# A change to a kernel

A Trainium2 kernel in raw Bass. Each change is traced through the code before it is run; then its result is given, and at the end why.

## The inputs

From the reference program:

~~~python
D_MODEL = 1024
BATCH = 1
SEQ = 256
DEPTH = 2
HEAD_DIM = 64
N_SB = 6
N_DSA = 6
N_IDX = 8
IDX_DIM = 64
TOPK_MAX = 256
N_HG = 4
HG_DK = 128
HG_DV = 64
D_FF = 4 * D_MODEL
ROPE_THETA = 500000.0
ROT_DIM = HEAD_DIM // 4
Q_BLOCK = 128
HG_CHUNK = 64
EPS = 1e-6
F_MIN = 1e-12
NEG = -1e30
W_SB = N_SB * HEAD_DIM
W_DSA = N_DSA * HEAD_DIM
W_HF = N_HG * HG_DK
W_HV = N_HG * HG_DV
IDX_SCALE = (IDX_DIM * N_IDX) ** -0.5
SPLITS = (W_SB, W_SB, W_SB,
          W_DSA, HEAD_DIM, HEAD_DIM,
          N_IDX * IDX_DIM, IDX_DIM, N_IDX,
          W_HF, W_HF, W_HV, W_HV,
          D_MODEL, D_MODEL, D_MODEL)
D_IN = sum(SPLITS)
N_MIXERS = 2
N_HY_LAYERS = (DEPTH + 1) // 2
N_AT_LAYERS = DEPTH // 2
D_MIX = D_MODEL
MEM_LEN = 256
MEM_HEADS = 4
D_MEM = MEM_HEADS * HEAD_DIM
D_MAIN = D_MIX - D_MEM
N_Q_HEADS = D_MAIN // HEAD_DIM
N_KV_HEADS = 4
GQA_GROUP = N_Q_HEADS // N_KV_HEADS
GRID_W = 64
ROPE_THETA_2 = 10000.0
ROPE_AXIS_DIM = HEAD_DIM // 2
HY_ORDER = 2
HY_SHORT = 3
def setup_inputs(seed=0):
    out = dict(first_inputs(seed))
    for name, value in second_inputs(seed + 1).items():
        if name != "x":
            out[name + "_2"] = value
    return out
def setup_inputs(seed=0):
    import zlib
    import numpy as np
    out = dict(_drawn_inputs(seed))
    spreads = {}
    factors = {'qn_dsa': 8.0,
     'kn_dsa': 8.0,
     'hgrn_lb': 3.936,
     'hgrn_onorm': 5.246,
     'ffn_norm_g_2': 3.47,
     'mem_norm_g_2': 8.0,
     'final_norm_g_2': 2.868,
     'hy_filt_b1_2': 5.543,
     'hy_filt_b2_2': 7.032,
     'hy_filt_freq_2': 8.0,
     'at_q_norm_g_2': 8.0,
     'at_k_norm_g_2': 8.0}
    for name, (base, spread) in spreads.items():
        noise = np.random.default_rng([zlib.crc32(name.encode()), seed]).standard_normal(out[name].shape)
        drawn = base * np.exp(spread * noise) if base else spread * noise
        out[name] = __import__('jax').numpy.asarray(drawn.astype(out[name].dtype))
    for name, factor in factors.items():
        out[name] = (out[name] * factor).astype(out[name].dtype)
    return out
~~~

## The kernel

This version passes the check below. Parts that the changes do not touch are left out, as marked.

~~~python
import math
from contextlib import ExitStack, contextmanager
import numpy as np
import concourse.bass as bass
from concourse import mybir
F32 = mybir.dt.float32
I32 = mybir.dt.int32
ALU = mybir.AluOpType
ACT = mybir.ActivationFunctionType
AX = mybir.AxisListType.X
P = 128
T = 256
NT = T // P
D = 1024
ND = D // P
DEPTH = 2
HD = 64
EPS = 1e-6
NEG = -1e30
# ... lines 20 to 24 left out
D_FF = 4 * D
# ... lines 26 to 34 left out
D_IN = C_GATE + 3 * D
# ... lines 36 to 38 left out
D_MAIN = 768
NM = D_MAIN // P
N_QH, N_KV, N_MEM = 12, 4, 4
N_EXP = 16
CAP = 2 * T // N_EXP
E_FF = 768
N_FEAT = 33
FILT = 64
# ... lines 47 to 52 stand in the diff
    def __init__(self, prog, name, start=0):
        self.prog, self.name, self.count = prog, name, start
        self.sem = prog.nc.alloc_semaphore(name)
        prog.counters.append(self)
    def mark(self):
        return Mark(self, self.count, self.prog.loop)
class Mark:
    def __init__(self, counter, count, loop):
        self.counter, self.count, self.loop = counter, count, loop
    def value(self):
        loop = self.loop
        if loop is None:
            return self.count
        per = loop.per.get(self.counter.name, 0)
        if loop.closed:
            return self.count + (loop.n - 1) * per
# ... lines 69 to 72 left out
class Engine:
    def __init__(self, prog, eng, name):
        self.prog, self.eng, self.name = prog, eng, name
        self.sig = Counter(prog, "s_" + name)
        self.seen = {}
    def __call__(self, *marks):
        for m in marks:
            if m is None:
                continue
            key = m.counter.name
# ... lines 83 to 88 left out
            self.eng.wait_ge(m.counter.sem, m.value())
        return self.eng
    def done(self, inst, counter=None):
        s = counter or self.sig
        inst.then_inc(s.sem, 1)
        s.count += 1
        return s.mark()
# ... lines 96 to 98 left out
class Program:
    def __init__(self, nc, per_iteration):
# ... lines 101 to 103 left out
        self.act = Engine(self, nc.scalar, "act")
        self.dve = Engine(self, nc.vector, "dve")
        self.pool = Engine(self, nc.gpsimd, "pool")
        self.sp = Engine(self, nc.sync, "sp")
# ... lines 108 to 116 stand in the diff
    def meet(self):
        marks = [e.sig.mark() for e in self.engines] + [self.used.mark()]
        for e in self.engines:
            e(*[m for m in marks if m.count])
        self.free_marks = [[] for _ in range(4)]
    @contextmanager
    def loop_of(self, name, n):
        loop = Loop(name, n, self.per_iteration.get(name, {}))
        start = {s.name: s.count for s in self.counters}
# ... lines 126 to 131 left out
        gave = {s.name: s.count - start.get(s.name, 0) for s in self.counters}
# ... lines 133 to 137 left out
        for s in self.counters:
            s.count += (n - 1) * gave.get(s.name, 0)
        self.units_used += (n - 1) * gave.get("used", 0)
    def dma(self, engine, name, pairs, *after):
        s = Counter(self, f"in_{name}")
        engine(*after)
        for to, of in pairs:
            engine.eng.dma_start(to, of).then_inc(s.sem, 16)
# ... lines 146 to 161 stand in the diff
        return i, self.psum[:, i, :, :]
    def give(self, i, *marks):
        self.free_marks[i] = list(marks)
        self.free_order.append(i)
class Kernel:
    def __init__(self, nc, per_iteration, ins, consts, out, probe=None):
        self.nc, self.ins, self.c, self.out = nc, ins, consts, out
        self.prog = Program(nc, per_iteration)
        p = self.prog
        self.PE, self.A, self.V, self.G = p.pe, p.act, p.dve, p.pool
        self.probes = probe
        self.room, self.names, self.fillers = ExitStack(), {}, []
    def probe(self, name, ap, *after):
        if self.probes is not None:
            o = self.nc.dram_tensor("dbg_" + name, tuple(ap.shape), F32, kind="ExternalOutput").ap()
            self.probes.append("dbg_" + name)
            m = self.prog.dma(self.G, "dbg_" + name, [(o, ap)], *after)
            self.G(m)
    def sb(self, name, shape, dt=F32):
        self.names[name] = self.names.get(name, 0) + 1
        name += f"_{self.names[name]}" if self.names[name] > 1 else ""
        return self.room.enter_context(self.nc.sbuf_tensor(name, shape, dt))
    def flat(self, t):
        return t[:, :, :].rearrange("p a b -> p (a b)")
# ... lines 186 to 192 left out
    def rstd(self, ss, n, out, after):
        V, A = self.V, self.A
        V(after)
        m = V.done(V.eng.tensor_scalar(out, ss, 1.0 / n, EPS, ALU.mult, ALU.add))
        A(m)
        m = A.done(A.eng.activation(out, out, ACT.Sqrt))
        V(m)
# ... lines 200 to 216 stand in the diff
        marks = []
        for c in range(0, ND, 4):
            i, ps = p.take()
            for k in range(4):
                for tt in range(NT):
                    o = ps[:, k // 2, (k % 2) * T + tt * P:(k % 2) * T + tt * P + P]
                    last = PE.eng.transpose(o, xn[:, tt, (c + k) * P:(c + k + 1) * P], self.ident[:, :])
            m = PE.done(last)
            A(m)
            V(m)
            for k in range(4):
                o, s = xT[:, c + k, :], ps[:, k // 2, (k % 2) * T:(k % 2) * T + T]
                g = gain[:, c + k:c + k + 1]
                if k // 2:
                    a = A.done(A.eng.activation(o, s, ACT.Copy, scale=g))
                else:
                    v = V.done(V.eng.tensor_scalar(o, s, g, None, ALU.mult))
            p.give(i, a, v)
            marks = [a, v]
        return marks
    def fill(self, n=1):
        for _ in range(n):
# ... lines 239 to 244 left out
    def project_T(self, src, xT, cols, evacuate):
        PE, p = self.PE, self.prog
        u = self.unit(src, ND, cols)
        n = cols // P
        i, ps = p.take()
# ... lines 250 to 255 left out
        flat = ps.rearrange("p a (b t) -> p (a b) t", t=T)[:, 0:n, :]
        p.give(i, *evacuate(n, flat, m))
    def project(self, src, xT, cols, evacuate):
        PE, p = self.PE, self.prog
        u = self.unit(src, ND, cols)
        i, ps = p.take()
        for tt in range(NT):
# ... lines 263 to 266 left out
        p.give(i, *evacuate(ps[:, :, 0:cols], m))
    def copy_to(self, dst, engine=None, scale=None):
        at = [0]
        def evacuate(n, ps, m):
            o = dst[:, at[0]:at[0] + n, :]
            at[0] += n
            return [self.copy(o, ps, m, engine, scale)]
        return evacuate
    def copy(self, o, i, m, engine=None, scale=None):
        engine = engine or self.A
        engine(m)
        if engine is self.A:
            r = engine.done(engine.eng.activation(o, i, ACT.Copy, scale=1.0 if scale is None else scale))
        elif scale is None:
            r = engine.done(engine.eng.tensor_copy(o, i))
        else:
# ... lines 283 to 318 stand in the diff
        p, c, ins, sb = self.prog, self.c, self.ins, self.sb
        PE, A, V, G = self.PE, self.A, self.V, self.G
        self.ident = sb("ident", [P, P])
        self.x = sb("x", [P, NT, D])
        self.xT = sb("xT", [P, ND, T])
        self.xn = sb("xn", [P, NT, D])
        self.ss = sb("ss", [P, 32])
        self.rs = sb("rs", [P, 32])
        m_x = p.dma(A, "x", [(self.x[:, :, :], ins["x"][0].rearrange("(a p) d -> p a d", p=P))])
        self.m_ident = p.dma(A, "ident", [(self.ident[:, :], c["ident"])])
        rows, at = [], 0
        self.col = {}
        for name in ("norm_mix", "norm_mlp", "hgrn_lb", "mix_norm_g_2", "ffn_norm_g_2", "mem_norm_g_2"):
            a = ins[name]
            n = math.prod(a.shape) // P
            flat = a.rearrange("a (b p) -> (a b) p", p=P) if len(a.shape) == 2 else a.rearrange("(b p) -> b p", p=P)
# ... lines 335 to 344 left out
        i, ps = p.take()
# ... lines 346 to 353 left out
        self.m_x = m_x
    def gains(self, name, l=0):
        at = self.col[name] + l * ND
        return self.par[:, 0, at:at + ND]
    def block1_memory(self):
        sb, p, c, A, G = self.sb, self.prog, self.c, self.A, self.G
        self.gate = sb("gate", [P, 4 * ND, T])
        self.mixT = sb("mixT", [P, ND, T])
# ... lines 362 to 369 left out
        self.work = sb("work", [P, NT, T])
        self.top8 = sb("top8", [P, NT, 8])
# ... lines 372 to 381 left out
        self.ones = sb("ones", [P, T])
# ... lines 383 to 392 left out
        V = self.V
# ... lines 394 to 404 left out
        at = self.col["hgrn_lb"]
# ... lines 406 to 426 left out
    def layer_vectors(self, l):
        p, V, G, ins = self.prog, self.V, self.G, self.ins
# ... lines 429 to 439 left out
    def held_back(self, t, *marks):
        G = self.G
# ... lines 442 to 444 left out
        PE, A, V, p = self.PE, self.A, self.V, self.prog
        PE(self.m_sqk)
        i, ps = p.take()
# ... lines 448 to 457 left out
        for f, src, kw in ((ACT.Abs, z, {}), (ACT.Exp, e, {"scale": -1.0}), (ACT.Ln, e, {"bias": 1.0})):
# ... lines 459 to 461 left out
        V.done(V.eng.scalar_tensor_tensor(out=e, in0=z, scalar=0.0, in1=e, op0=ALU.max, op1=ALU.add))
# ... lines 463 to 468 left out
    def sb_weights(self, c):
        PE, A, G = self.PE, self.A, self.G
        i, ps, e, m = self.sb_state[c]
# ... lines 472 to 488 left out
        PE, p = self.PE, self.prog
        e, m = self.sb_state[c]
        PE(m, self.m_sv)
        i, ps = p.take()
# ... lines 493 to 506 left out
        PE, V, G, p = self.PE, self.V, self.G, self.prog
# ... lines 508 to 531 left out
    def dsa_rows(self):
        V, G = self.V, self.G
# ... lines 534 to 544 left out
        for tt in range(NT):
            V.done(V.eng.tensor_tensor(qk[:, tt], qk[:, tt], r[:, tt].unsqueeze(2).broadcast_to((P, 7, HD)), ALU.mult))
        V(V.last)
        for tt in range(NT):
# ... lines 549 to 555 left out
        for tt in range(NT):
# ... lines 557 to 568 left out
        for tt in range(NT):
# ... lines 570 to 573 left out
    def dsa_turn(self):
        PE, p, d = self.PE, self.prog, self.dsa
        PE(self.m_rows)
        dup = self.dup
        def src(j, tt):
# ... lines 579 to 583 left out
        order = [4, 5, 6, 7, 8, 0, 1, 2, 3]
        for g in range(0, 9, 4):
# ... lines 586 to 592 left out
            flat = ps.rearrange("p a (b t) -> p (a b) t", t=T)
# ... lines 594 to 603 left out
    def dsa_index(self, tt):
        PE, A, V, G, p = self.PE, self.A, self.V, self.G, self.prog
# ... lines 606 to 608 left out
        hs = 4 if tt else 8
        first = True
        for h0 in range(0, N_IDX, hs):
# ... lines 612 to 624 left out
            for j in range(h0, h0 + hs):
# ... lines 626 to 633 left out
                first = False
# ... lines 635 to 638 left out
    def dsa_select(self):
        V = self.V
# ... lines 641 to 645 left out
        for r in range(K_TOP // 8):
            src = self.score if r == 0 else self.work
            for tt in range(NT):
                if r:
                    V.eng.wait_ge(step, n_step - 1)
                V.eng.max(out=self.top8[:, tt, :], in_=src[:, tt, 0:(tt + 1) * P]).then_inc(step, 1)
                n_step += 1
            for tt in range(NT):
                n = (tt + 1) * P
                V.eng.wait_ge(step, n_step - 1)
                V.eng.match_replace(out=self.work[:, tt, 0:n], in_to_replace=self.top8[:, tt, :],
                                    in_values=src[:, tt, 0:n], imm_value=TINY).then_inc(step, 1)
                n_step += 1
        V.eng.wait_ge(step, n_step)
        for tt in range(NT):
# ... lines 661 to 669 left out
        PE, A, V, p = self.PE, self.A, self.V, self.prog
# ... lines 671 to 717 left out
        i, ps = p.take()
# ... lines 719 to 732 left out
        A, V = self.A, self.V
# ... lines 734 to 748 left out
        A, V = self.A, self.V
# ... lines 750 to 765 left out
        PE, V, p = self.PE, self.V, self.prog
# ... lines 767 to 789 left out
        PE, V, p = self.PE, self.V, self.prog
# ... lines 791 to 837 left out
        PE, A, V, p = self.PE, self.A, self.V, self.prog
        self.fill()
        PE(self.m_att, self.m_hvg)
        i, ps = p.take()
        for tt in range(NT):
# ... lines 843 to 864 left out
        i, ps = p.take()
# ... lines 866 to 872 left out
    def mlp(self, l, ds):
        A, V, G, p, ins = self.A, self.V, self.G, self.prog, self.ins
        xn = self.normed_rows(self.x, self.xn, *self.m_xs)
        ready = self.turned(self.xn, self.xT, self.gcur[:, ND:], *xn)
        self.PE(*ready)
        hid, at = self.gate, [0]
        self.hid_marks = []
        def evacuate(n, ps, m):
            o = hid[:, at[0]:at[0] + n, :]
            at[0] += n
# ... lines 883 to 885 left out
            self.hid_marks.append(V.done(V.eng.tensor_tensor(o, o, o, ALU.mult)))
            return [m]
        w = ins["w_up"][ds(l, 1), :, :].rearrange("a d n -> (a d) n")
        for c in range(0, D_FF, 384):
# ... lines 890 to 896 stand in the diff
        self.gatebuf = self.big2[:, :, :]
        self.hg_oT = self.skT[:, 0:2, :]
# ... lines 899 to 904 stand in the diff
            self.sb_state, self.sb_free = {}, [None, None]
            self.hw_free = [None, None]
            self.m_sc = [None] * NT
# ... lines 908 to 910 left out
            xn = self.normed_rows(self.x, self.xn)
            V(self.m_cur)
            A(self.m_cur)
            ready = self.turned(self.xn, self.xT, self.gcur[:, 0:ND], *xn)
            PE(*ready)
            w = ins["w_in"][ds(l, 1), :, :].rearrange("a d n -> (a d) n")
            xT = self.xT
            self.project_T(w[:, C_SQ:C_SQ + 384], xT, 384, self.copy_to(self.sqT, scale=HD ** -0.5))
            self.project_T(w[:, C_SK:C_SK + 384], xT, 384, self.copy_to(self.skT))
# ... lines 920 to 941 left out
            at = [0]
# ... lines 943 to 984 left out
            br = {n: ins[n][ds(l, 1), :, :].rearrange("a d n -> (a d) n") for n in ("w_br_sb", "w_br_dsa", "w_br_hgrn", "w_out")}
# ... lines 986 to 988 left out
            self.fillers[4:4] = [
                lambda: self.project(w[:, C_HI:C_HI + 256], xT, 256, evac(self.hvg[:, :, 0:256])),
                lambda: self.project(w[:, C_HI + 256:C_HI + 512], xT, 256, silu_hg)]
# ... lines 992 to 999 left out
            self.hg_small()
            m_hg = self.hg_out()
            self.fill(len(self.fillers))
# ... lines 1003 to 1009 stand in the diff
        G, V, PE = self.G, self.V, self.PE
        self.mkT = sb("mkT", [P, DEPTH, 2, T])
        self.mv = sb("mv", [P, DEPTH, NT, N_MEM * HD])
        self.router = sb("router", [P, DEPTH, ND, N_EXP])
        self.iota = sb("iota", [P, CAP])
        self.mainT = sb("mainT", [P, ND, T])
        self.cqT = sb("cqT", [P, 2, T])
        self.prob = self.flat(self.xn).rearrange("p (k h t) -> p k h t", k=2, h=4)
        self.probT = self.flat(self.xT).rearrange("p (k a h q) -> p k a h q", k=2, a=NT, h=4)
        self.st = sb("st", [P, 64])
        pairs = [(self.router[:, i], ins["router_w_2"][i].rearrange("(c p) e -> p c e", p=P)) for i in range(DEPTH)]
        self.m_c2 = p.dma(G, "consts2", pairs + [(self.iota[:, :], c["iota"])])
        self.att_free = [None, None]
    def memory_units(self):
        units = []
# ... lines 1025 to 1030 left out
    def attend_scores(self, k, tt, qT, kT, scale):
        PE, A, V, p = self.PE, self.A, self.V, self.prog
        i, ps = p.take()
# ... lines 1034 to 1044 left out
        for q in range(4):
            m = A.done(A.eng.activation(pr[:, q, :], ps[:, q // 2, (q % 2) * T:(q % 2 + 1) * T], ACT.Exp,
                                        scale=scale, bias=mx[:, q:q + 1], accum_out=sm[:, q:q + 1]))
# ... lines 1048 to 1052 left out
    def attend_values(self, k, tt, v, oT, m):
        PE, A, V, p = self.PE, self.A, self.V, self.prog
        pr, pt = self.prob[:, k], self.probT[:, k]
        PE(m)
        i, ps = p.take()
# ... lines 1058 to 1062 left out
        ma = self.copy(pt[:, 0].rearrange("p h q -> p (h q)"), ps[:, 0, :], m, A)
        mv = self.copy(pt[:, 1].rearrange("p h q -> p (h q)"), ps[:, 1, :], m, V)
        p.give(i, ma, mv)
        PE(ma, mv)
        i, ps = p.take()
# ... lines 1068 to 1100 left out
        A, V = self.A, self.V
# ... lines 1102 to 1117 left out
    def hyena_filters(self):
        p, ins, c, sb = self.prog, self.ins, self.c, self.sb
        PE, A, V, G = self.PE, self.A, self.V, self.G
        with self.scope():
# ... lines 1122 to 1127 left out
            hs = sb("hs", [P, NT, NC2])
            hd = sb("hd", [P, NT, NC2])
            h1, h2 = self.cqT[0:FILT, 0, :], self.cqT[0:FILT, 1, :]
            tmp = self.mainT[0:FILT, 6, :]
            ones = self.mainT[:, 7, 0:P]
# ... lines 1133 to 1136 left out
            skip = self.spec_i0[0:1, :]
            m_mem = p.dma(p.sp, "mem", [(mem[:, :, :], ins["mem_2"][0].rearrange("(a p) d -> p a d", p=P))], G.last)
            m = p.dma(p.sp, "filt", [
# ... lines 1140 to 1142 left out
                + [(vec[:, k:k + 1], ins[n].rearrange("a f -> f a")) for k, n in
                   enumerate(("hy_filt_b1_2", "hy_filt_b2_2", "hy_filt_freq_2"))])
            m_ones = V.done(V.eng.memset(ones, 1.0))
            A(m_mem)
            V(m_mem)
            xn = self.normed_rows(mem, self.xn)
            A(*xn)
            PE(*self.turned(self.xn, self.xT, self.gains("mem_norm_g_2"), *xn))
# ... lines 1151 to 1153 left out
            for w, src, b, dst in ((w1, featsT[:, :], 0, h1), (w2, h1, 1, h2)):
                i, ps = p.take()
                m = PE.done(PE.eng.matmul(ps[0:FILT, 0, 0:T], w[:, :], src, start=True, stop=True))
                m = self.sine(ps[0:FILT, 0, 0:T], vec[:, b:b + 1], vec[:, 2:3], dst, tmp, m)
                p.give(i, m)
# ... lines 1159 to 1164 stand in the diff
                    for tt in range(NT):
                        i, ps = p.take()
                        for d in range(2):
                            at = (2 * o + d) * D_MAIN + q * 384
                            last = PE.eng.matmul(ps[:, d, 0:384], h2[:, tt * P:(tt + 1) * P], w3[:, at:at + 384],
                                                 start=True, stop=True)
                        m = PE.done(last)
                        V(m, m_taps)
# ... lines 1173 to 1181 left out
                    for n in range(4):
                        last = PE.eng.matmul(ps[:, 0, 0:384], ones, mag[:, n // 2, n % 2, :], start=n == 0, stop=n == 3)
                    m = m_mag = PE.done(last)
                    V(m)
                    m = V.done(V.eng.tensor_scalar(rn, ps[:, 0, 0:384], 1e-6, None, ALU.add))
                    p.give(i, m)
                    V(m)
                    V.done(V.eng.reciprocal(rn, rn))
                    V.done(V.eng.tensor_tensor(hs[:, :, blk], taps[:, :, 0, :], taps[:, :, 1, :], ALU.add))
                    m_taps = V.done(V.eng.tensor_tensor(hd[:, :, blk], taps[:, :, 0, :], taps[:, :, 1, :], ALU.subtract))
                    V(m_taps)
# ... lines 1193 to 1204 stand in the diff
                            last = PE.eng.matmul(ps[:, b, 0:384], self.dft[:, tt, fc * P:(fc + 1) * P],
# ... lines 1206 to 1213 stand in the diff
            for q in range(0, 4, 2):
                i, ps = p.take()
                for b in range(2):
                    for tt in range(NT):
                        last = PE.eng.matmul(ps[0:1, b, 0:384], self.dft[:, tt, T:T + 1],
                                             hs[:, tt, (q + b) * 384:(q + b + 1) * 384], start=tt == 0, stop=tt == 1)
# ... lines 1220 to 1224 left out
    def spectrum(self, z, zf, m):
        PE, A, V, p = self.PE, self.A, self.V, self.prog
        PE(*m)
        marks = []
        for fc in range(4):
# ... lines 1230 to 1239 left out
    def filtered(self, o, zf, pf, tmp, marks):
        V, G = self.V, self.G
        V(*marks)
        G(*marks, V.last)
        done = []
        for b in range(2):
            c = slice(b * 384, (b + 1) * 384)
            k = slice(o * D_MAIN + b * 384, o * D_MAIN + (b + 1) * 384)
            sp = self.spec
# ... lines 1249 to 1258 left out
            done.append(V.done(V.eng.tensor_tensor(pf[1][:, :, c], pf[1][:, :, c], tmp[:, :, c], ALU.add)))
        return done
    def hyena(self):
        p, ins, sb = self.prog, self.ins, self.sb
        PE, A, V, G = self.PE, self.A, self.V, self.G
        NU = 3 * NM
        with self.scope():
# ... lines 1266 to 1269 left out
            self.m_dft = p.dma(G, "dft", [(self.dft[:, :, :], self.c["dft"]), (self.idft[:, :, :], self.c["idft"])])
            self.hyena_filters()
            uT = sb("uT", [P, NU, T + 2])
            ucT = sb("ucT", [P, NU, T])
# ... lines 1274 to 1283 stand in the diff
            def streams(c0):
                def f(n, ps, m):
                    m = self.copy(uT[:, c0:c0 + n, 1:T + 1], ps, m, A)
                    V(m)
# ... lines 1288 to 1290 left out
                    for j in (1, 2):
                        for k in range(c0, c0 + n):
                            V(V.last)
                            uc_marks[k] = V.done(V.eng.scalar_tensor_tensor(
                                out=ucT[:, k, :], in0=uT[:, k, j:j + T], scalar=sw[:, j * NU + k:j * NU + k + 1],
                                in1=ucT[:, k, :], op0=ALU.mult, op1=ALU.add))
                    return [m]
                return f
            order = [12, 15, 0, 3, 6, 9]
# ... lines 1300 to 1324 left out
            for b in range(2):
# ... lines 1326 to 1336 left out
                xz.append(m)
            halves = self.filtered(1, zf, pf, tmp, self.spectrum(z, zf, xz))
            m_cross = self.attend(self.cross_jobs(0))
            for b in range(2):
                PE(halves[b])
                i, ps = p.take()
                for q in range(3):
                    for fc in range(4):
                        last = PE.eng.matmul(ps[:, q // 2, (q % 2) * T:(q % 2) * T + T],
                                             pf[fc // 2][:, fc % 2, (3 * b + q) * P:(3 * b + q + 1) * P],
                                             self.idft[:, fc, :], start=fc == 0, stop=fc == 3)
                m = PE.done(last)
                V(m)
                m = V.done(V.eng.tensor_tensor(self.mainT[:, 3 * b:3 * b + 3, :],
# ... lines 1351 to 1357 stand in the diff
        NH = N_QH + N_KV
        W = (NH + N_KV) * HD
        with self.scope():
            qkv = sb("qkv", [P, NT, W])
            gain = sb("gain", [P, 2, HD])
            cs = sb("cs", [P, NT, 2, 2, 16])
            tmp = sb("tmp3", [P, 4, 512])
            dup = sb("dup", [P, NT, N_KV, 2, HD])
            qT = sb("qT", [P, NM, T])
            kT = sb("kT", [P, N_KV, T])
            m_in = p.dma(G, "gqa", [
# ... lines 1369 to 1378 stand in the diff
                self.project(w[:, c:c + n], self.xT, n, lambda ps, m, c=c, n=n: [self.copy(qkv[:, :, c:c + n], ps, m)])
            m_qkv = self.m_copy
            self.project_T(w[:, W:W + 256], self.xT, 256, self.copy_to(self.cqT))
            PE(self.m_copy)
            m_cross = self.attend(self.cross_jobs(1))
            V(m_qkv, m_in)
            marks = []
            for tt in range(NT):
# ... lines 1387 to 1392 left out
                m = V.done(V.eng.tensor_reduce(self.st[:, 32:48], sq.rearrange("p (h e) -> p h e", e=HD), AX, ALU.add))
# ... lines 1394 to 1413 left out
            srcs = [lambda tt, c=c: qkv[:, tt, c * P:(c + 1) * P] for c in range(NM)]
            srcs += [lambda tt, c=c: dup[:, tt, c].rearrange("p a b -> p (a b)") for c in range(N_KV)]
            dst = [qT[:, c, :] for c in range(NM)] + [kT[:, c, :] for c in range(N_KV)]
            for g, n in ((0, 4), (4, 2), (6, 4)):
                i, ps = p.take()
                for q in range(n):
                    for tt in range(NT):
                        last = PE.eng.transpose(ps[:, q // 2, (q % 2) * T + tt * P:(q % 2) * T + tt * P + P], srcs[g + q](tt), self.ident[:, :])
                m = PE.done(last)
                o = qT[:, g:g + n, :] if g < NM else kT[:, g - NM:g - NM + n, :]
                m = self.copy(o, ps.rearrange("p a (b t) -> p (a b) t", t=T)[:, 0:n, :], m)
                p.give(i, m)
            PE(m)
            per = N_QH // N_KV
            jobs = [(tt, lambda h, g=g: qT[self.half(h), 2 * g + h // 2, :],
                     lambda h, g=g: kT[self.half(h), (4 * g + h) // per, :],
# ... lines 1430 to 1464 stand in the diff
                    last = PE.eng.matmul(ps[:, 0, tt * N_EXP:(tt + 1) * N_EXP], self.xT[:, d, tt * P:(tt + 1) * P],
                                         self.router[:, i, d, :], start=d == 0, stop=d == ND - 1)
            m = PE.done(last)
# ... lines 1468 to 1470 left out
            lg = ps[:, 0, 0:NT * N_EXP].rearrange("p (a e) -> p a e", a=NT)
            V.done(V.eng.tensor_reduce(s[:, 0:NT], lg, AX, ALU.max))
            V(V.last)
            m = V.done(V.eng.tensor_tensor(af, lg, s[:, 0:NT].unsqueeze(2).broadcast_to((P, NT, N_EXP)), ALU.subtract))
# ... lines 1475 to 1478 left out
            V.done(V.eng.tensor_reduce(s[:, 4:4 + NT], af, AX, ALU.add))
# ... lines 1480 to 1482 left out
            m = V.done(V.eng.tensor_tensor(af, af, s[:, 4:4 + NT].unsqueeze(2).broadcast_to((P, NT, N_EXP)), ALU.mult))
            PE(m)
            k, ps = p.take()
            for tt in range(NT):
# ... lines 1487 to 1506 stand in the diff
                last = PE.eng.transpose(ps[:, 0, tt * N_EXP:(tt + 1) * N_EXP], slot[:, tt * P:(tt + 1) * P], self.ident[0:N_EXP, 0:N_EXP])
            m = PE.done(last)
            V(m)
            m = V.done(V.eng.tensor_copy(slots[:, :, :], ps[:, 0, 0:NT * N_EXP].rearrange("p (a e) -> p a e", a=NT)))
            p.give(k, m)
            V(m, self.m_c2)
            for tt in range(NT):
                pk = pick[:, tt].rearrange("p (e r) -> p e r", r=CAP)
                V.done(V.eng.tensor_tensor(pk, slots[:, tt, :].unsqueeze(2).broadcast_to((P, N_EXP, CAP)),
                                           self.iota[:, :].unsqueeze(1).broadcast_to((P, N_EXP, CAP)), ALU.is_equal))
            V(V.last)
            for tt in range(NT):
                pk, sh = (t[:, tt].rearrange("p (e r) -> p e r", r=CAP) for t in (pick, share))
                m = V.done(V.eng.tensor_tensor(sh, pk, aff[:, tt, :].unsqueeze(2).broadcast_to((P, N_EXP, CAP)), ALU.mult))
            PE(m)
            k, ps = p.take()
            for g in range(NG):
                for tt in range(NT):
                    last = PE.eng.transpose(ps[:, g // 2, (g % 2) * T + tt * P:(g % 2) * T + tt * P + P],
                                            share[:, tt, g * P:(g + 1) * P], self.ident[:, :])
            m = PE.done(last)
            m = self.copy(shareT[:, :, :], ps.rearrange("p a (b t) -> p (a b) t", t=T), m)
            p.give(k, m)
# ... lines 1530 to 1535 stand in the diff
        V.done(V.eng.tensor_copy(pick_g[:, :, :], pick[:, :, ds(g * P, P)]))
        m_sh = V.done(V.eng.tensor_copy(share_g[:, :], shareT[:, ds(g, 1), :].rearrange("p a t -> p (a t)")))
        PE(m_sh)
        k, ps = p.take()
        for d in range(ND):
            for tt in range(NT):
                last = PE.eng.matmul(ps[:, d // 4, (d % 4) * P:(d % 4 + 1) * P], self.xn[:, tt, d * P:(d + 1) * P],
# ... lines 1543 to 1546 left out
        for d in range(ND):
            o, s, gn = xgT[:, d, :], ps[:, d // 4, (d % 4) * P:(d % 4 + 1) * P], gain[:, d:d + 1]
            if d < 4:
                a = A.done(A.eng.activation(o, s, ACT.Copy, scale=gn))
# ... lines 1551 to 1554 left out
        ky, py = p.take()
# ... lines 1556 to 1577 left out
        def down(e):
# ... lines 1579 to 1589 left out
            for r0 in range(0, NM, 3):
                u = self.unit(w[r0 * P:(r0 + 3) * P, :], 3, D)
# ... lines 1592 to 1596 left out
                m = PE.done(last, p.used)
# ... lines 1598 to 1601 left out
            up(e)
            down(e - 1)
        m = down(3)
        ma = self.copy(y[:, 0, :], py[:, 0, :], m, A)
# ... lines 1606 to 1611 stand in the diff
                last = PE.eng.matmul(ps[:, b, :], share_g[:, tt * P:(tt + 1) * P], y[:, b, :], start=True, stop=True)
            m = PE.done(last)
# ... lines 1614 to 1620 stand in the diff
        self.experts(0)
        self.gqa()
        self.experts(1)
    def finish(self):
        p, V, A = self.prog, self.V, self.A
# ... lines 1626 to 1634 stand in the diff
                m = V.done(V.eng.tensor_tensor(self.xn[:, tt, :], self.xn[:, tt, :], g[:, :], ALU.mult))
                self.prog.sp(m)
                self.nc.sync.dma_start(out[:, tt, :], self.xn[:, tt, :]).then_inc(stored.sem, 16)
                stored.count += 16
            self.prog.sp(stored.mark())
# ... lines 1640 to 1647 left out
def constants():
# ... lines 1649 to 1676 left out
    scale = np.full(2 * T, 2.0)
    scale[0] = scale[T] = 1.0
# ... lines 1679 to 1695 left out
def build(new_bass, arrays):
    per_iteration = {}
    for _ in range(2):
        nc = new_bass()
        aps = {n: nc.dram_tensor(n, a.shape, F32, kind="ExternalInput").ap() for n, a in arrays.items()}
        ins = {n[3:]: a for n, a in aps.items() if n.startswith("in_")}
# ... lines 1702 to 1713 left out
~~~

## The check

Each version is built for the chip and then run in the instruction-level simulator with its race detector on. The run must end, and the outputs must be finite and agree with the reference within bounds. A version can fail by a data race, a semaphore race, a deadlock, NaN or inf, wrong values, a read of memory that it has not written, or a refusal by the build. The simulator fills memory that was never written with NaN and refuses most reads of bytes that still belong to an earlier tile.

## Change 1, to the kernel above

~~~diff
--- before.py
+++ after.py
@@ -47,6 +47,7 @@
 ORD = 2
 NC2 = ORD * D_MAIN
 SLOTS = 6
+MORE = 6
 SLOT = 3072
 TINY = -3.0e38
 class Counter:
@@ -108,9 +109,10 @@
         self.engines = (self.pe, self.act, self.dve, self.pool)
         self.used = Counter(self, "used", SLOTS)
         nc.tensor.sem_inc(self.used.sem, SLOTS)
-        self.landed = [Counter(self, f"landed{i}") for i in range(SLOTS)]
+        self.landed = [Counter(self, f"landed{i}") for i in range(SLOTS + MORE)]
         self.ring = nc.alloc_sbuf_tensor("ring", [P, SLOTS, SLOT], F32)
-        self.units = self.units_used = 0
+        self.order = [(self.ring, i) for i in range(SLOTS)]
+        self.units_used = 0
         self.psum = nc.alloc_psum_tensor("psum", [P, 4, 2, 512], F32)
         self.free_marks = [[] for _ in range(4)]
         self.free_order = [0, 1, 2, 3]
@@ -146,16 +148,24 @@
             s.count += 16
         return s.mark()
     def unit(self, src, rows, cols):
-        slot = self.units % SLOTS
+        slot = self.order.pop(0)
+        self.order.append(slot)
+        ring, at = slot
         need = Mark(self.used, self.units_used + 1, self.loop)
         self.sp(need)
-        s = self.landed[slot]
-        view = self.ring[:, slot, 0:rows * cols].rearrange("p (c n) -> p c n", c=rows)
+        s = self.landed[at if ring is self.ring else SLOTS + at]
+        view = ring[:, at, 0:rows * cols].rearrange("p (c n) -> p c n", c=rows)
         self.nc.sync.dma_start(view, src.rearrange("(c p) n -> p c n", p=P)).then_inc(s.sem, 16)
         s.count += 16
-        self.units += 1
         self.units_used += 1
         return view, s.mark()
+    def grow(self, more):
+        self.pe.eng.sem_inc(self.used.sem, MORE)
+        self.used.count += MORE
+        self.order += [(more, i) for i in range(MORE)]
+    def shrink(self):
+        self.units_used += MORE
+        self.order = [s for s in self.order if s[0] is self.ring]
     def take(self):
         i = self.free_order.pop(0)
         self.pe(*self.free_marks[i])
@@ -200,17 +210,17 @@
         return V.done(V.eng.reciprocal(out, out))
     def normed_rows(self, x, xn, *after):
         V, A = self.V, self.A
-        A(*after)
-        V(*after)
-        for tt in range(NT):
+        after = after or [None] * NT
+        out = []
+        for tt, m in enumerate(after):
+            A(m)
+            V(m)
             m = A.done(A.eng.activation(xn[:, tt, :], x[:, tt, :], ACT.Square,
                                         accum_out=self.ss[:, tt:tt + 1]))
-        m = self.rstd(self.ss[:, 0:NT], D, self.rs[:, 0:NT], m)
-        A(m)
-        V(m)
-        ma = A.done(A.eng.activation(xn[:, 0, :], x[:, 0, :], ACT.Copy, scale=self.rs[:, 0:1]))
-        mv = V.done(V.eng.tensor_scalar(xn[:, 1, :], x[:, 1, :], self.rs[:, 1:2], None, ALU.mult))
-        return ma, mv
+            m = self.rstd(self.ss[:, tt:tt + 1], D, self.rs[:, tt:tt + 1], m)
+            V(m)
+            out.append(V.done(V.eng.tensor_scalar(xn[:, tt, :], x[:, tt, :], self.rs[:, tt:tt + 1], None, ALU.mult)))
+        return out
     def turned(self, xn, xT, gain, *after):
         PE, A, V, p = self.PE, self.A, self.V, self.prog
         PE(*after, self.m_ident)
@@ -283,36 +293,40 @@
             r = engine.done(engine.eng.tensor_scalar(o, i, scale, None, ALU.mult))
         self.m_copy = r
         return r
-    def accumulate(self, srcs, lhsT, x, after):
+    def accumulate(self, srcs, lhsT, x, ready):
         PE, V, p = self.PE, self.V, self.prog
-        PE(*after)
+        PE(*ready(0))
         i, pa = p.take()
         j, pb = p.take()
         pair = (pa, pb)
-        k, nk = 0, sum(r for _, r in srcs)
-        for src, rows in srcs:
+        for n, (src, at, rows) in enumerate(srcs):
+            PE(*(ready(n) if n else ()))
             u = self.unit(src, rows, D)
-            for r in range(rows):
-                for tt in range(NT):
-                    for h in range(2):
-                        last = PE.eng.matmul(pair[tt][:, h, :], lhsT[:, k, tt * P:(tt + 1) * P],
-                                             u[:, r, h * 512:(h + 1) * 512],
-                                             start=k == 0, stop=k == nk - 1)
-                k += 1
-            m = PE.done(last, p.used)
-        V(m)
+            end = n == len(srcs) - 1
+            steps = [(r, tt) for r in range(rows) for tt in range(NT)]
+            if end:
+                steps.sort(key=lambda s: s[1])
+            for r, tt in steps:
+                for h in range(2):
+                    last = PE.eng.matmul(pair[tt][:, h, :], lhsT[:, at + r, tt * P:(tt + 1) * P],
+                                         u[:, r, h * 512:(h + 1) * 512],
+                                         start=n == 0 and r == 0, stop=end and r == rows - 1)
+                if end and (r, tt) == (rows - 1, 0):
+                    m0 = PE.done(last)
+            m1 = PE.done(last, p.used)
         marks = []
-        for tt in range(NT):
+        for tt, m in ((0, m0), (1, m1)):
+            V(m)
             marks.append(V.done(V.eng.tensor_tensor(x[:, tt, :], x[:, tt, :],
                                                     pair[tt].rearrange("p a b -> p (a b)"), ALU.add)))
         p.give(i, marks[0])
         p.give(j, marks[1])
         return marks
-    def row_panels(self, w, n):
-        out, at = [], 0
+    def row_panels(self, w, n, first=0):
+        out, at = [], first
         while at < n:
             r = min(3, n - at)
-            out.append((w[at * P:(at + r) * P, :], r))
+            out.append((w[at * P:(at + r) * P, :], at, r))
             at += r
         return out
     def setup(self):
@@ -890,7 +904,8 @@
             n = min(384, D_FF - c)
             self.project_T(w[:, c:c + n], self.xT, n, evacuate)
         w = ins["w_down"][ds(l, 1), :, :].rearrange("a d n -> (a d) n")
-        self.m_xs = self.accumulate(self.row_panels(w, D_FF // P), hid, self.x, [self.hid_marks[-1]])
+        self.m_xs = self.accumulate(self.row_panels(w, D_FF // P), hid, self.x,
+                                    lambda n: [self.hid_marks[n]])
     def block1(self):
         p, ins, A, V, PE = self.prog, self.ins, self.A, self.V, self.PE
         self.block1_memory()
@@ -899,6 +914,7 @@
         self.dsa_oT = self.sqT[:, :, :]
         A(self.m_x)
         V(self.m_x)
+        p.sp(self.m_x)
         ds = bass.ds
         self.topk_step = p.nc.alloc_semaphore("topk_step")
         with p.loop_of("layers", DEPTH) as l:
@@ -1003,7 +1019,7 @@
             b_hg = self.branch(2, br["w_br_hgrn"], 2, self.hg_oT, lambda: [m_hg])
             next(b_hg)
             m = next(b_hg)
-            self.m_xs = self.accumulate(self.row_panels(br["w_out"], ND), self.mixT, self.x, [m])
+            self.m_xs = self.accumulate(self.row_panels(br["w_out"], ND), self.mixT, self.x, lambda n: [m])
             self.mlp(l, ds)
     def block2_memory(self):
         sb, p, ins, c = self.sb, self.prog, self.ins, self.c
@@ -1159,6 +1175,7 @@
                 PE(m)
             PE(m_ones, self.m_dft)
             m_mag = m_taps = None
+            m_filt = []
             for o in range(ORD):
                 for q in range(2):
                     blk = slice(o * D_MAIN + q * 384, o * D_MAIN + (q + 1) * 384)
@@ -1193,12 +1210,13 @@
                     r = rn.unsqueeze(1).broadcast_to((P, NT, 384))
                     V.done(V.eng.tensor_tensor(hs[:, :, blk], hs[:, :, blk], r, ALU.mult))
                     m = V.done(V.eng.tensor_tensor(hd[:, :, blk], hd[:, :, blk], r, ALU.mult))
-            V(m)
-            m = V.done(V.eng.tensor_tensor(hs[0:1, 0, :], hs[0:1, 0, :], skip, ALU.add))
-            PE(m)
-            for fc in range(4):
-                src = hs if fc < 2 else hd
-                for q in range(0, 4, 2):
+                V(m)
+                row = slice(o * D_MAIN, (o + 1) * D_MAIN)
+                m_filt.append(V.done(V.eng.tensor_tensor(hs[0:1, 0, row], hs[0:1, 0, row], skip[:, row], ALU.add)))
+            for q in range(0, 4, 2):
+                PE(m_filt[q // 2])
+                for fc in range(4):
+                    src = hs if fc < 2 else hd
                     i, ps = p.take()
                     for b in range(2):
                         for tt in range(NT):
@@ -1206,8 +1224,11 @@
                                                  src[:, tt, (q + b) * 384:(q + b + 1) * 384], start=tt == 0, stop=tt == 1)
                     m = PE.done(last)
                     o = self.spec[:, fc, q * 384:(q + 2) * 384].rearrange("p (b n) -> p b n", b=2)
-                    m = self.copy(o, ps[:, :, 0:384], m, A if q else V)
+                    m = self.copy(o, ps[:, :, 0:384], m, A)
                     p.give(i, m)
+                if q == 0:
+                    A(m_taps)
+                    self.m_xn = self.normed_rows(self.x, self.xn, *self.m_xs)
             V(*[e.last for e in (A, V)])
             V.done(V.eng.tensor_copy(self.spec_i0[:, :], self.spec[:, 0, :]))
             V.done(V.eng.memset(self.spec[0:1, 2, :], 0.0))
@@ -1274,10 +1295,7 @@
             xv = sb("xv", [P, NT, 2 * D_MAIN])
             V.done(V.eng.memset(uT[:, :, 0:1], 0.0))
             V.done(V.eng.memset(uT[:, :, T + 1:T + 2], 0.0))
-            V(self.m_xs[0], self.m_xs[1])
-            A(*self.m_xs)
-            xn = self.normed_rows(self.x, self.xn)
-            PE(*self.turned(self.xn, self.xT, self.gains("mix_norm_g_2", 0), *xn))
+            PE(*self.turned(self.xn, self.xT, self.gains("mix_norm_g_2", 0), *self.m_xn))
             w = ins["hy_w_in_2"][0]
             sw = self.par[:, 1, :]
             uc_marks = {}
@@ -1351,7 +1369,8 @@
                                                ps.rearrange("p a (b t) -> p (a b) t", t=T)[:, 0:3, :],
                                                ucT[:, NM + 3 * b:NM + 3 * b + 3, :], ALU.mult))
                 p.give(i, m)
-            self.m_xs = self.accumulate(self.row_panels(ins["w_out_2"][0], ND), self.mainT, self.x, [m, *m_cross])
+            self.m_xs = self.accumulate(self.row_panels(ins["w_out_2"][0], ND), self.mainT, self.x, lambda n: [m, *m_cross])
+            self.m_xn = self.normed_rows(self.x, self.xn, *self.m_xs)
     def gqa(self):
         p, ins, sb = self.prog, self.ins, self.sb
         PE, A, V, G = self.PE, self.A, self.V, self.G
@@ -1369,10 +1388,7 @@
                 (gain[:, 0, :], ins["at_q_norm_g_2"].broadcast_to((P, HD))),
                 (gain[:, 1, :], ins["at_k_norm_g_2"].broadcast_to((P, HD))),
                 (cs[:, :, :, :, :], self.c["axial"])])
-            V(*self.m_xs)
-            A(*self.m_xs)
-            xn = self.normed_rows(self.x, self.xn)
-            PE(*self.turned(self.xn, self.xT, self.gains("mix_norm_g_2", 1), *xn))
+            PE(*self.turned(self.xn, self.xT, self.gains("mix_norm_g_2", 1), *self.m_xn))
             w = ins["at_w_in_2"][0]
             for c in range(0, W, 384):
                 n = min(384, W - c)
@@ -1430,35 +1446,35 @@
                      lambda kt, h, g=g: qkv[:, kt, (NH + (4 * g + h) // per) * HD:(NH + (4 * g + h) // per + 1) * HD],
                      self.mainT[:, 2 * g:2 * g + 2, :]) for g in range(3) for tt in range(NT)]
             m = self.attend(jobs)
-            self.m_xs = self.accumulate(self.row_panels(ins["w_out_2"][1], ND), self.mainT, self.x, m + m_cross)
+            self.m_xs = self.accumulate(self.row_panels(ins["w_out_2"][1], ND), self.mainT, self.x, lambda n: m + m_cross)
+            self.m_xn = self.normed_rows(self.x, self.xn, *self.m_xs)
     def experts(self, i):
         p, ins, sb = self.prog, self.ins, self.sb
         PE, A, V, G = self.PE, self.A, self.V, self.G
         NG = N_EXP // 4
         with self.scope():
             aff = sb("aff", [P, NT, N_EXP])
-            affT = sb("affT", [N_EXP, T])
-            work = sb("work2", [N_EXP, T])
+            affT, work = (self.cqT[0:N_EXP, k, :] for k in range(2))
+            main, xT = self.flat(self.mainT), self.flat(self.xT)
+            W = N_EXP * CAP
+            pick = main[:, 0:NT * W].rearrange("p (a w) -> p a w", a=NT)
+            share = main[:, NT * W:2 * NT * W].rearrange("p (a w) -> p a w", a=NT)
+            shareT = xT[:, 0:NG * T].rearrange("p (a t) -> p a t", a=NG)
+            xgT = xT[:, NG * T:NG * T + ND * P].rearrange("p (a t) -> p a t", a=ND)
             slot = sb("slot", [N_EXP, T])
             ones = sb("ones3", [N_EXP, T])
             top8 = sb("top8b", [N_EXP, 8])
             slots = sb("slots", [P, NT, N_EXP])
-            pick = sb("pick", [P, NT, N_EXP * CAP])
-            share = sb("share", [P, NT, N_EXP * CAP])
-            shareT = sb("shareT", [P, NG, T])
             pick_g = sb("pick_g", [P, NT, P])
             share_g = sb("share_g", [P, T])
-            xgT = sb("xgT", [P, ND, P])
             sig = sb("sig", [P, 2, 256])
             hid = sb("hid", [P, 2, 256])
             hidT = sb("hidT", [P, 2, 2, 96])
             y = sb("y", [P, 2, 512])
+            p.grow(sb("more_ring", [P, MORE, SLOT]))
             m_ones = V.done(V.eng.memset(ones[:, :], 1.0))
-            V(*self.m_xs)
-            A(*self.m_xs)
-            xn = self.normed_rows(self.x, self.xn)
             gain = self.gains("ffn_norm_g_2", i)
-            PE(*self.turned(self.xn, self.xT, gain, *xn), self.m_c2)
+            PE(*self.turned(self.xn, self.xT, gain, *self.m_xn), self.m_c2)
             k, ps = p.take()
             for tt in range(NT):
                 for d in range(ND):
@@ -1487,20 +1503,20 @@
                 last = PE.eng.transpose(ps[0:N_EXP, 0, tt * P:(tt + 1) * P], aff[:, tt, :], self.ident[:, :])
             m = PE.done(last)
             V(m)
-            m = V.done(V.eng.tensor_copy(affT[:, :], ps[0:N_EXP, 0, 0:T]))
+            m = V.done(V.eng.tensor_copy(affT, ps[0:N_EXP, 0, 0:T]))
             p.give(k, m)
             for r in range(CAP // 8):
                 src = affT if r == 0 else work
                 V(V.last)
-                V.done(V.eng.max(out=top8[:, :], in_=src[:, :]))
+                V.done(V.eng.max(out=top8[:, :], in_=src))
                 V(V.last)
-                V.done(V.eng.match_replace(out=work[:, :], in_to_replace=top8[:, :], in_values=src[:, :], imm_value=TINY))
+                V.done(V.eng.match_replace(out=work, in_to_replace=top8[:, :], in_values=src, imm_value=TINY))
             V(V.last)
-            V.done(V.eng.tensor_scalar(work[:, :], work[:, :], 2 * NEG, None, ALU.is_lt))
+            V.done(V.eng.tensor_scalar(work, work, 2 * NEG, None, ALU.is_lt))
             V(V.last, m_ones)
-            V.done(V.eng.tensor_tensor_scan(slot[:, :], ones[:, :], work[:, :], 0.0, ALU.mult, ALU.add))
+            V.done(V.eng.tensor_tensor_scan(slot[:, :], ones[:, :], work, 0.0, ALU.mult, ALU.add))
             V(V.last)
-            m = V.done(V.eng.tensor_tensor(slot[:, :], slot[:, :], work[:, :], ALU.mult))
+            m = V.done(V.eng.tensor_tensor(slot[:, :], slot[:, :], work, ALU.mult))
             PE(m)
             k, ps = p.take()
             for tt in range(NT):
@@ -1530,6 +1546,8 @@
             ds = bass.ds
             with p.loop_of(f"experts{i}", NG) as g:
                 self.expert_group(i, g, ds, pick, pick_g, shareT, share_g, xgT, sig, hid, hidT, y, gain)
+            p.shrink()
+            self.m_xn = self.normed_rows(self.x, self.xn, *self.m_xs)
     def expert_group(self, i, g, ds, pick, pick_g, shareT, share_g, xgT, sig, hid, hidT, y, gain):
         p, ins = self.prog, self.ins
         PE, A, V = self.PE, self.A, self.V
@@ -1606,6 +1624,7 @@
         mv = self.copy(y[:, 1, :], py[:, 1, :], m, V)
         p.give(ky, ma, mv)
         PE(ma, mv)
+        self.m_xs = []
         for tt in range(NT):
             k, ps = p.take()
             for b in range(2):
@@ -1614,7 +1633,7 @@
             V(m)
             m = V.done(V.eng.tensor_tensor(self.x[:, tt, :], self.x[:, tt, :], ps.rearrange("p a b -> p (a b)"), ALU.add))
             p.give(k, m)
-        self.m_xs = [m]
+            self.m_xs.append(m)
     def block2(self):
         self.block2_memory()
         self.hyena()
@@ -1626,9 +1645,7 @@
         with self.scope():
             g = self.sb("final_gain", [P, D])
             m = p.dma(self.G, "final", [(g[:, :], self.ins["final_norm_g_2"].unsqueeze(0).broadcast_to((P, D)))])
-            V(m)
-            marks = self.normed_rows(self.x, self.xn, *self.m_xs)
-            V(*marks)
+            V(m, *self.m_xn)
             stored = Counter(p, "stored")
             out = self.out[0].rearrange("(a p) d -> p a d", p=P)
             for tt in range(NT):
~~~

### Trace

1. The hunks, in order.
 - `MORE`, 12 `landed` semaphores, and the list `order` in place of `units % SLOTS`.
 - `unit`, `grow`, `shrink`: slot choice and the counts on `used`.
 - `normed_rows`: per-row waits, `ss`/`rs` one column at a time, both rows scaled on VectorE.
 - `accumulate`, `row_panels`: readiness per panel, last panel sorted by `tt`, marks m0 and m1.
 - `mlp`: `hid_marks[n]`. `block1`: SP waits for `m_x`.
 - Filters: `m_filt` per order, spectrum copies all on ScalarE, `normed_rows(self.x, ...)` moved in at `q == 0`.
 - `hyena`, `gqa`, `experts`, `finish`: consume `m_xn`.
 - `experts`: `affT`/`work` in `cqT`, `pick`/`share` in `mainT`, `shareT`/`xgT` in `xT`, `more_ring` added.
 - `expert_group`: `m_xs` becomes two marks.

2. Slots before `grow`. `used` starts at 6, and unit n waits for n+1. Unit 0 passes at once; unit 6 waits for 7, one consumed unit, and takes slot 0. Pop and append yields the same rotation as the modulo did, so block 1 keeps its slots.

3. Slots after `grow`. Let N units precede it, all consumed. `used` is 6+N, then 12+N. The list holds six ring slots, oldest first, then six new ones. Unit N waits for N+1, which means units through N-6 are consumed; it takes that unit's slot. Unit N+5 waits for N+6. Unit N+6 waits for N+7, which needs the increment, and takes `more[0]`. Unit N+12 waits for N+13, so unit N is consumed. The numbers hold if the increment follows the consumption.

4. Can `self.pe.eng.sem_inc(self.used.sem, MORE)` overtake matmuls still running? The Trainium skill's PSUM page says a sequencer instruction waits only for dispatch of earlier ones, so PE order alone gives nothing. An early +6 could satisfy `V(m1)` or an SP wait. What closes it would be `meet`, in which each of `self.engines` waits on `[self.used.mark()]` and on all their marks. The body of `scope` is left out; scoped buffers already need such a meeting when their bytes are reused. This is the main dependence on an unseen line, and no printed line contradicts it.

5. The same meeting would protect the first write of `more_ring` over old scope bytes: SP reaches it only past N+7, hence after PE's increment.

6. Static slots inside the expert loop. The body is traced once and run four times, so its unit count must be a multiple of 12. `down` takes 2 units per expert; `up` is left out, say k. The old body, with static `units % 6`, needed 4(2+k) divisible by 6 for the rotation to carry from trip to trip, so 2+k is a multiple of 3 and 4(2+k) a multiple of 12. All four trips therefore start on the same slot. Each `landed` counter rises equally per trip, as the per-iteration arithmetic expects.

7. `shrink`. After the loop `used` is 12+U in step-3 counting. `units_used` becomes U+6, so the next unit waits for U+7, that is consumed ≥ U-5. The j-th kept ring slot (j from 0) had position at most j+6 in the 12-list, so its last unit is at most U-6+j; the wait for unit U+j covers exactly that. A second `grow` starts from a consistent pair of counts.

8. `accumulate` in `mlp`. 4096 columns in steps of 384 give 11 calls, 11 marks; `row_panels` gives ten panels of 3 and one of 2. Panel 0 reads `hid` 0..2, panel 5 reads 15..17, panel 10 reads 30..31, matching the marks. For the last panel the order is (0,0),(1,0),(0,1),(1,1). m0 sits on the second matmul of (1,0); m1 on the last of (1,1). `start=n == 0 and r == 0` opens each of four separate banks once. VectorE reads `pair[0]` after m0 while PE writes `pair[1]`'s banks: no collision. Matmuls complete in order, so m0 covers both banks of its row.

9. `normed_rows`. ScalarE squares row 0, `rstd` crosses V, A, V, and `V(m)` precedes the scale, so the VectorE read of `rs` has its semaphore. Row 1 uses its own columns. VectorE's write of `xn[:, tt]` follows the Square through `V(after)` in `rstd`. Each `after` list has two marks: `accumulate` returns two, `expert_group` now appends two, and the bare calls get `[None] * NT`.

10. The call inside the filters. Who still reads `xn`? The memory rows' transposes: `turned` made ScalarE wait for both PE groups. `A(m_taps)` suggests `taps` lies in `xn`; the layout lines are left out. `m_taps` is the last read of `taps`, and VectorE had already waited for the matmul over `mag`. Could `rn`, read after `m_taps`, be overwritten? Row 1's Square follows row 0's Sqrt, which waits for a VectorE mark issued after those multiplies. Only an `rn` in row 0 would be exposed; no printed line places it there.

11. `m_filt`. Order 0's mark comes after its `hs` and `hd` multiplies, since VectorE waited on `m`. PE waits `m_filt[0]` before blocks 0..1 and `m_filt[1]` before 2..3. `skip[:, row]` has 768 columns, like `hs[0:1, 0, row]`.

12. `xn` from there to `turned`: no printed line writes it, and the first `attend` comes after the transposes. At the ends of `hyena` and `gqa`, ScalarE overwrites `prob` after its own evacuation copies, each of which waited for the transposes of `prob`.

13. Aliases in `experts`. `xT` has 2048 words per partition: 4·256 + 8·128 = 2048. `mainT` holds 1024 + 1024. The router matmuls read `xT` before `shareT` is written: VectorE consumed their PSUM, PE waited for VectorE, and the copy waits for later PE work. The gather reads `self.xn`, not `xT`. `pick` follows VectorE's wait for `accumulate`. `affT` and `work` are at partitions 0..15 of `cqT`, whose readers ended earlier. `ds` on an access pattern already occurs on `ins`.

14. Space, per partition. Base: ident 512; x, xT, xn, mainT 32,768; ss and rs 256; mkT 4096; mv 4096; router 1024; iota 128; cqT 2048; st 256, sum 45,184. Ring 73,728. Scope: 14,112 of small buffers plus 73,728. Total 206,752 against about 212,992. `par` is not printed; 80 columns in one plane and 54 in the other suggest near 1 KiB. The total cannot be closed, but nothing printed exceeds it.

15. Removed waits. `V(*m_xs)`/`A(*m_xs)` at the users move into `normed_rows`. In `finish`, `V(m, *self.m_xn)` covers the gain and both rows. SP's wait on `m_x` follows a DMA that ScalarE queued in `setup`; no cycle appears.

16. Weighing. No certain fault emerged. The riskiest new access is the reuse of ring and scope bytes behind `sem_inc`, closed by `meet`'s wait on `self.used.mark()` if `scope` calls it; next come the tight space and the unseen place of `rn`. The forecast is a pass.

Verdict before the run: it passes the check (chance of passing: 76 in 100).

### Result

The version passed the check.

## Why change 1 passed

A near version failed with a data race:

~~~text
RaceCondition: Single-core race (core 0)
WRITE(xn) without proper synchronization with prior op READ(xn) which is DVE instruction #545, but this WRITE is only synchronized with DVE instructions through #542.
Prior Instruction I-3600 : DVE TensorTensor out=[dt.float32@hd_set+1152:[[3072, 128], [1536, 2], [1, 384]]] in=[dt.float32@xn_set:[[2048, 128], [768, 2], [1, 384]], dt.float32@xn_set+384:[[2048, 128], [768, 2], [1, 384]]] op=AluOpType.subtract  update:S[s_dve]++1
[cut]
~~~

From that version to this one:

~~~diff
--- before.py
+++ after.py
@@ -1228,4 +1228,5 @@
                     p.give(i, m)
                 if q == 0:
+                    A(m_taps)
                     self.m_xn = self.normed_rows(self.x, self.xn, *self.m_xs)
             V(*[e.last for e in (A, V)])
~~~

The weak place is the moved `self.normed_rows(self.x, self.xn, *self.m_xs)` inside the filter code. Its first ScalarE Square writes `xn[:, 0, :]`, words 0 to 1023 of each partition. The message shows that `taps` lies in `xn`: the subtract into `hd` at offset 1152 reads `xn_set` at offsets 0 and 384 with a step of 768, words 0 to 1535. Offset 1152 is 768 + 384, so this is the last block, o = 1 and q = 1.

`A(m_taps)` keeps it right. `m_taps` is the mark of exactly that subtract, and ScalarE waits for it before the Square.

The near version lacks only that line. There the write was ordered only through DVE #542, while the read is #545. #542 is likely the `tensor_scalar` into `rn`: reciprocal, add and subtract follow it. Its mark goes to `p.give(i, m)`, so it likely reached ScalarE through a later `take` by PE and the spectrum copy. `m_filt[0]` belongs to the earlier order and cannot cover the read. The writing instruction is cut from the message; likely it is row 0's Square.

The rule comes from the message: a write needs a semaphore path from the earlier read on another engine. The Trainium skill likewise says that engines synchronize only through semaphores.

On a chip. No chip run of this version is shown, and a pass in the simulator leaves that open.

The trace in hindsight. The forecast was right. Step 10 decided it: it took `A(m_taps)` as a sign that `taps` lies in `xn`, and named the mark as the last read. 

The near message settles the open layout. `taps` fills words 0 to 1535, all of row 0, so the exposed case of step 10, an `rn` in row 0, is excluded unless `rn` shared live `taps` bytes. The pass settles the space doubt of step 14 for this build: the printed buffers recount to 206,752 bytes.

Step 4 and step 5 rest on the left-out body of `scope`. The pass agrees with a call of `meet` there but does not show it. Step 6 rests on the left-out `up`.

To carry over. When a normalisation is moved earlier into a shared buffer such as `xn`, find the last read of every view laid over that buffer and check that the first new writer's engine waits for that read's own mark or a later one of the reading engine, not for an earlier one that arrives through PSUM reuse.
